# A change to a kernel

A Trainium2 kernel in Tile. Each change is traced through the code before it is run; then its result is given, and at the end why.

## The inputs

From the reference program:

~~~python
D_MODEL = 1024
BATCH = 1
SEQ = 256
DEPTH = 2
CHUNK = 64
Q_BLOCK = 128
MLA_HEADS = 8
MLA_NOPE = 64
MLA_ROPE = 32
MLA_V = 64
MLA_Q_RANK = 256
MLA_KV_RANK = 128
ROPE_THETA = 10000.0
CONV_GROUPS = 4
CONV_GROUP_WIDTH = 64
CONV_CH = CONV_GROUPS * CONV_GROUP_WIDTH
CONV_WIDTH = 3
SB_HEADS = 4
SB_HEAD_DIM = 64
SB_WIDTH = SB_HEADS * SB_HEAD_DIM
D_MIX = MLA_HEADS * MLA_V + CONV_CH + SB_WIDTH
IN_SIZES = (MLA_Q_RANK, MLA_KV_RANK, MLA_ROPE,
            CONV_CH, CONV_CH, CONV_CH,
            SB_WIDTH, SB_WIDTH, SB_WIDTH)
IN_COLS = sum(IN_SIZES)
IN_SPLITS = tuple(int(v) for v in np.cumsum(IN_SIZES)[:-1])
PEER_HEADS = 8
PEER_N_KEYS = 128
PEER_N_EXPERTS = PEER_N_KEYS * PEER_N_KEYS
PEER_D_KEY = 256
PEER_HALF = PEER_D_KEY // 2
PEER_TOPK = 16
PEER_TOKEN_BLOCK = 128
LN_EPS = 1e-5
RMS_EPS = 1e-6
DEEPNORM_ALPHA = (2.0 * DEPTH) ** 0.25
DEEPNORM_BETA = (8.0 * DEPTH) ** -0.25
NEG_INF = -1e30
GRID_W = 64
CTX_LEN = 256
HEAD_DIM = 64
N_Q_HEADS = 8
def setup_inputs(seed=0):
    out = dict(first_inputs(seed))
    for name, value in second_inputs(seed + 1).items():
        if name != "x":
            out[name + "_2"] = value
    return out
def setup_inputs(seed=0):
    import zlib
    import numpy as np
    out = dict(_drawn_inputs(seed))
    spreads = {}
    factors = {'q_norm_g': 8.0,
     'kv_norm_g': 8.0,
     'norm_pre_mix_2': 2.801,
     'norm_post_mix_2': 2.749,
     'norm_post_ffn_2': 2.94,
     'sink_2': 64.0}
    for name, (base, spread) in spreads.items():
        noise = np.random.default_rng([zlib.crc32(name.encode()), seed]).standard_normal(out[name].shape)
        drawn = base * np.exp(spread * noise) if base else spread * noise
        out[name] = __import__('jax').numpy.asarray(drawn.astype(out[name].dtype))
    for name, factor in factors.items():
        out[name] = (out[name] * factor).astype(out[name].dtype)
    return out
~~~

## The kernel

This version passes the check below. Parts that the changes do not touch are left out, as marked.

~~~python
import math
from contextlib import ExitStack, contextmanager
from functools import partial
import numpy as np
import concourse.bass as bass
import concourse.tile as tile
from concourse import mybir
from concourse._compat import with_exitstack
import concourse._compat as _compat
def _quiet(msg, *args, **kwargs):
    pass
_compat.warn_once_per_call_stack = _quiet
# ... lines 13 to 22 left out
OP = mybir.AluOpType
# ... lines 24 to 26 left out
S, D, L = 256, 1024, 2
KB = D // 128
# ... lines 29 to 42 left out
def _consts():
    p = np.arange(128)[:, None]
    c = np.arange(128)[None, :]
    cols = []
# ... lines 47 to 59 left out
    ph = np.full((128, 1), math.pi / 2)
# ... lines 61 to 71 left out
    return np.concatenate(cols, axis=1)
def _consts2():
    cols = []
# ... lines 75 to 80 left out
    for nm, m in (("CN", np.cos(ang) / 128.0), ("SN", -np.sin(ang) / 128.0)):
# ... lines 82 to 84 left out
    for nm, m in (("C64", np.cos(a64)), ("S64", np.sin(a64))):
# ... lines 86 to 112 left out
    return np.concatenate(cols, axis=1)
CONST1 = _consts()
CONST2 = _consts2()
def _layout(inp):
# ... lines 117 to 120 left out
    def cols(v, nb):
        return v.reshape(v.shape[:-1] + (nb, 128)).swapaxes(-1, -2)
# ... lines 123 to 142 left out
    small = [cols(g["q_norm_g"], 2), cols(g["kv_norm_g"], 1),
# ... lines 144 to 166 left out
def kernel_body(ctx: ExitStack, tc: tile.TileContext, a: dict, out: bass.AP, upto=99):
    nc = tc.nc
    V, SC, T, G, SP = nc.vector, nc.scalar, nc.tensor, nc.gpsimd, nc.sync
    const = ctx.enter_context(tc.tile_pool(name="const", bufs=1))
    small = ctx.enter_context(tc.tile_pool(name="small", bufs=2))
    ring = ctx.enter_context(tc.tile_pool(name="ring", bufs=3))
    dram = ctx.enter_context(tc.tile_pool(name="dram", bufs=1, space=DRAM))
    RAW, NHL = 5, 5
    def pool(name, side=None):
        return tc.tile_pool(name=name, bufs=1, side=side, reuse_waits="tile")
    PP = [None, {}]
    @contextmanager
    def banks(name, **tags):
        old = list(PP)
        with tc.tile_pool(name="ps_" + name, bufs=1, space=PSUM, reuse_waits="tile") as p:
            PP[:] = [p, tags]
            yield
        PP[:] = old
    def bank(shape, name, tag):
        return PP[0].tile(shape, F32, name=name, tag=tag, bufs=PP[1][tag])
# ... lines 187 to 193 left out
    def x_tile():
        return const.tile([128, 2, D], F32, name="x", tag="x8", bufs=1)
    X = [x_tile()]
    def flat(ap):
        return ap.rearrange("p a b -> p (a b)")
    def bcast_row(ap, n):
        return bass.AP(tensor=ap.tensor, offset=ap.offset, ap=[[0, 128], [1, n]])
    def raw_tile(src, shape):
        r = ring.tile([128] + shape, F32, name="raw", tag="raw", bufs=RAW)
        SP.dma_start(r, src)
        return r
    def split(dst_h, dst_l, src):
        SC.activation(dst_h, src, AF.Copy)
        return V.tensor_tensor(dst_l, src, dst_h, op=OP.subtract).ins
    LAST = [None]
    def wtile(src, shape, cuts=None):
        r = raw_tile(src, shape)
        parts = []
        c0 = 0
        for cut in cuts or [shape[0] // 2] * 2:
            sh = [cut] + shape[1:]
            h = ring.tile([128] + sh, F32R, name="wh", tag="wh", bufs=NHL)
            lo = ring.tile([128] + sh, F32R, name="wl", tag="wl", bufs=NHL)
            LAST[0] = split(h, lo, r[:, c0:c0 + cut])
            parts.append((h, lo))
            c0 += cut
        return parts
    def mm3(o, lh, ll, rh, rl, first, last):
        T.matmul(o, lh, rh, start=first, stop=False)
        T.matmul(o, lh, rl, start=False, stop=False)
        T.matmul(o, ll, rh, start=False, stop=last)
    def gemm_t(o, w, hh, hl, n0, n1):
        for k in range(KB):
            wh, wl = w[k // 4]
            mm3(o, wh[:, k % 4], wl[:, k % 4], hh[:, k, n0:n1], hl[:, k, n0:n1], k == 0, k == KB - 1)
    cT2 = const.tile([128, KB, 2, 16], F32, name="cT2")
    c8 = const.tile([128, 24], F32, name="c8")
    SP.dma_start(c8[:, 0:8], a["c1"])
    SP.dma_start(c8[:, 8:24], a["c2"])
    SC.activation(c8, c8, AF.Silu)
    for i in range(2):
        V.tensor_copy(cT2[:, :, i], c8[:, 8 + 8 * i:16 + 8 * i, None].to_broadcast([128, KB, 16]))
    def cvec(blk, k):
        if blk == 1:
            return c8[:, k:k + 1].to_broadcast([128, 32])
        return cT2[:, k]
# ... lines 240 to 250 stand in the diff
        ps = adabank.tile([128, 512], F32, name="adap", tag="ada")
# ... lines 252 to 258 stand in the diff
                T.matmul(ps[32 * q:32 * q + 32, :], cvec(blk, k), r[q // 2][:, 512 * (q % 2):512 * (q % 2) + 512],
                         start=k == 0, stop=k == KB - 1, skip_group_check=True, tile_position=(0, 32 * q))
            yield
        m = bias
        if add is None:
            V.tensor_tensor(m, ps, bias, op=OP.add)
        else:
            V.scalar_tensor_tensor(m, ps, cst(add), bias, op0=OP.add, op1=OP.add)
        ns = 1 if blk == 1 else 2
        rows = [h for h in range(2) if 2 * pair + h in (2, 5)]
        for s in range(ns):
            for h in rows:
                d = dram.tile([1, 1024], F32, name=f"mod{blk}{l}{pair}{s}")
                SP.dma_start(d.rearrange("a (b n) -> (a b) n", b=2), m[16 * s + 64 * h:64 * h + 64:32, :])
                mods[blk, l, 2 * pair + h, s] = d
        ps = adabank.tile([128, 4, 2, 2, 2, 16], F32, name="adat", tag="ada")
        for c in range(4):
            T.transpose(ps[:, c].rearrange("p a b s i -> p (a b s i)"), m[:, 128 * c:128 * c + 128], ident)
        for s in range(ns):
            for h in range(2):
                if h not in rows:
                    t = mcols[:, NC[0]:NC[0] + 8]
                    NC[0] += 8
                    V.tensor_copy(t.rearrange("p (b c) -> p c b", c=4), ps[:, :, h, :, s, 0])
                    mods[blk, l, 2 * pair + h, s] = t
    def mod_cols(blk, l, part, s=0):
        return mods[blk, l, part, s]
    def mod_row(dst, blk, l, part, s=0):
        SP.dma_start(dst, bcast_row(mods[blk, l, part, s], D))
    class Filler:
        def __init__(self, *gens, tied=False):
            self.gens = list(gens)
            self.debt = 0.0
            self.tied = tied
        def run(self, budget=1e9):
            self.debt += budget
            with tc.issue_after(LAST[0]) if self.tied else ExitStack():
                while self.gens and self.debt > 0:
                    try:
                        self.debt -= next(self.gens[0]) or 1.0
                    except StopIteration:
# ... lines 300 to 322 stand in the diff
        return o
# ... lines 324 to 335 stand in the diff
            if kind == "ln":
                SC.activation(xn[:, c], xt[:, c], AF.Identity, scale=r, bias=nb)
            else:
                V.tensor_scalar(xn[:, c], xt[:, c], r, None, op0=OP.mult)
            pt = bank([128, 4, 128], "hTp", tag)
# ... lines 341 to 343 left out
            for j in range(4):
                k = 4 * h + j
                if j % 2:
                    SC.activation(hf[:, k], pt[:, j], AF.Identity, scale=scc[:, k:k + 1], bias=shc[:, k:k + 1])
                else:
                    V.tensor_scalar(hf[:, k], pt[:, j], scc[:, k:k + 1], shc[:, k:k + 1], op0=OP.mult, op1=OP.add)
            k = slice(4 * h, 4 * h + 4)
            split(hh[:, k, t0:t0 + 128], hl[:, k, t0:t0 + 128], hf[:, k])
    Ttab = const.tile([128, S], F32, name="Ttab")
    Tnat = const.tile([128, 2, 64], F32, name="Tnat")
    def rope_tables():
        with pool("rope") as p:
            pi = p.tile([128, S], I32, name="pi")
            SP.dma_start(pi, bcast_row(a["pos"], S))
            an = p.tile([128, S], F32, name="an")
            V.tensor_copy(an, pi)
            V.tensor_scalar(an, an, cst("invf"), None, op0=OP.mult)
            kk = p.tile([128, S], F32, name="kk")
            V.tensor_scalar(kk, an, 1.0 / TWO_PI, MAGIC, op0=OP.mult, op1=OP.add)
            V.tensor_scalar(kk, kk, MAGIC, None, op0=OP.subtract)
            for c in (C1, C2, C3):
                V.scalar_tensor_tensor(an, kk, -c, an, op0=OP.mult, op1=OP.add)
            V.tensor_scalar(an, an, cst("phase"), None, op0=OP.add)
            V.tensor_scalar(kk, an, math.pi, -TWO_PI, op0=OP.is_gt, op1=OP.mult)
            V.tensor_tensor(an, an, kk, op=OP.add)
            V.tensor_scalar(an, an, math.pi, -math.pi, op0=OP.min, op1=OP.max)
            SC.activation(an, an, AF.Sin)
            V.tensor_scalar(Ttab, an, cst("sign"), None, op0=OP.mult)
            V.memset(Ttab[0:64], 1.0)
            pt = bank([128, 2, 128], "ropep", "m")
# ... lines 374 to 387 stand in the diff
            cw = p.tile([128, 9], F32, name="cw")
# ... lines 389 to 396 stand in the diff
            qln = p.tile([128, 2, 384], F32, name="qln")
            krn = p.tile([128, 2, 128], F32, name="krn")
            V.memset(krn, 0.0)
            proj = {n: p.tile([128, 2, S], F32, name="t" + n) for n in ("sq", "sk", "cb", "cc")}
            ph = sth.enter_context(pool(f"mixh{l}"))
            hh = ph.tile([128, KB, S], F32R, name="hh")
            hl = ph.tile([128, KB, S], F32R, name="hl")
            with pool(f"mixx{l}") as px:
                for tb in range(2):
                    make_hT(px, X[0][:, tb], "ln", sc, sh, hh, hl, 128 * tb, "m")
            pat = sth.enter_context(pool(f"mixa{l}"))
            pn = [[bank([128, 512], f"pn{tb}{c}", "m") for c in range(2)] for tb in range(2)]
            for k in range(KB):
                w = wtile(a["w1n"][l, 128 * k:128 * k + 128, :], [672], (416, 256))
                for tb in range(2):
                    t = slice(128 * tb, 128 * tb + 128)
                    for c, n in enumerate((416, 256)):
                        mm3(pn[tb][c][:, :n], hh[:, k, t], hl[:, k, t], w[c][0][:, :n], w[c][1][:, :n],
                            k == 0, k == KB - 1)
            for tb in range(2):
                pq, pv = pn[tb]
                junk = ph.tile([128, 256], F32, name="junk", bufs=2)
                ss = small.tile([128, 2], F32, name="ss2")
                SC.activation(junk, pq[:, 0:256], AF.Square, accum_out=ss[:, 0:1])
                SC.activation(junk[:, :128], pq[:, 256:384], AF.Square, accum_out=ss[:, 1:2])
                v = small.tile([128, 2], F32, name="ve2")
                V.tensor_scalar(v[:, 0:1], ss[:, 0:1], 1.0 / 256, RMS_EPS, op0=OP.mult, op1=OP.add)
                V.tensor_scalar(v[:, 1:2], ss[:, 1:2], 1.0 / 128, RMS_EPS, op0=OP.mult, op1=OP.add)
                ra = ph.tile([128, 2, 32], F32, name="ra", bufs=2)
# ... lines 426 to 430 left out
                r = power(v)
                V.tensor_scalar(qln[:, tb, 0:256], pq[:, 0:256], r[:, 0:1], None, op0=OP.mult)
                V.tensor_scalar(qln[:, tb, 256:384], pq[:, 256:384], r[:, 1:2], None, op0=OP.mult)
                SC.activation(sbv[:, tb], pv[:, 0:256], AF.Copy)
            order = ("cb", "cc", "ch", "sq", "sk")
            def turned(nm):
                i = 2 * order.index(nm)
# ... lines 438 to 444 stand in the diff
            turned("sq")
            turned("sk")
            wuq = pat.tile([128, 2, 8, 128], F32, name="wuq")
            SP.dma_start(wuq.rearrange("p a h c -> p (a h c)"), a["wuq"][l])
            wukv = pat.tile([128, 1024], F32, name="wukv")
            SP.dma_start(wukv, a["wukv"][l])
            lat = pat.tile([128, 3, S], F32, name="lat")
            kT = pat.tile([128, 8, S], F32, name="kT")
            pt = [bank([128, 2, S], f"latT{i}", "m") for i in range(2)]
# ... lines 454 to 460 left out
            SC.activation(kT[64:128, 0:4], krb, AF.Copy)
# ... lines 462 to 464 left out
            for hp in range(4):
# ... lines 466 to 469 left out
                SC.activation(kT[:64, 2 * hp:2 * hp + 2], ps[:64], AF.Copy)
                ps = bank([128, 2, S], "pq", "m")
# ... lines 472 to 476 left out
            for tb in range(2):
                ps = bank([128, 512], "pv", "m")
                T.matmul(ps, lat[:, 2, 128 * tb:128 * tb + 128], wukv[:, 512:1024], start=True, stop=True)
                SC.activation(vm[:, tb], ps, AF.Copy)
            PT = pat.tile([128, 8, 384], F32, name="PT")
            units = [(0, 0, 128), (0, 4, 128), (1, 0, 256), (1, 2, 256), (1, 4, 256), (1, 6, 256)]
            def soft(qb, hs, nk):
                nh = 512 // nk
# ... lines 485 to 491 stand in the diff
                V.tensor_scalar(mx[:, :nh], mx[:, :nh], -MLA_SCALE, None, op0=OP.mult)
                P = pat.tile([128, 512], F32, name="P", bufs=6).rearrange("p (h k) -> p h k", h=nh)
                sm = small.tile([128, 4], F32, name="sm", bufs=6)
                for j in range(nh):
                    SC.activation(P[:, j], ps[:, j], AF.Exp, scale=MLA_SCALE, bias=mx[:, j:j + 1], accum_out=sm[:, j:j + 1])
# ... lines 497 to 504 left out
            for h in range(4):
                pz = bank([128, 384], "pz", "m")
                r = slice(64 * (h % 2), 64 * (h % 2) + 64)
# ... lines 508 to 552 left out
            for s0 in (0, 128, 256):
                pa = bank([128, 4, 128], "pa", "m")
# ... lines 555 to 572 left out
            with banks(f"o{l}", pm=2), pool(f"mixo{l}") as p:
                rows = p.tile([128, 3, D], F32, name="rows1")
                mod_row(rows[:, 0], 1, l, 2)
                for i in range(2):
                    SP.dma_start(rows[:, 1 + i], bcast_row(a["rows1"][l, i], D))
                pm = [bank([128, 2, 512], f"pm{tb}", "pm") for tb in range(2)]
                korder = (4, 5, 0, 1, 2, 3, 6, 7)
                def out_mm(i, k, tb, w):
                    t = slice(128 * tb, 128 * tb + 128)
                    for n in range(2):
                        mm3(pm[tb][:, n], catH[:, k, t], catL[:, k, t], w[n][0], w[n][1], i == 0, i == KB - 1)
                kept = []
                for i, k in enumerate(korder):
                    w = p.tile([128, 2, 2, 512], F32R, name=f"wok{i}")
                    r = raw_tile(a["wo"][l, 128 * k:128 * k + 128, :], [1024])
                    for n in range(2):
                        split(w[:, n, 0], w[:, n, 1], r[:, 512 * n:512 * n + 512])
                    kept.append((i, k, [(w[:, n, 0], w[:, n, 1]) for n in range(2)]))
# ... lines 591 to 605 stand in the diff
            for tb in range(2):
                make_hT(p, X[0][:, tb], "ln", sc, sh, hh, hl, 128 * tb, "g")
            xd = dram.tile([2, 128, D], F32, name=f"xd{l}")
            for tb in range(2):
                SP.dma_start(xd[tb], X[0][:, tb])
            pk = p.tile([128, 16, 128], F32, name="pk")
            SP.dma_start(flat(pk), a["pk"][l])
# ... lines 613 to 615 left out
            def top16(v, ix, src):
                tmp = p.tile([128, 128], F32, name="ttmp", bufs=2)[:, :src.shape[-1]]
# ... lines 618 to 678 left out
            def top_first(b4, tb):
                for blk in range(4 * b4, 4 * b4 + 4):
                    top16(tk[tb]["v"][:, blk // 2, blk % 2], tk[tb]["ix"][:, blk // 2, blk % 2], s[tb][:, blk])
                    yield 1.0
            def scores(blk, q, pss):
                for tb in range(2):
                    T.matmul(pss[tb][:, blk % 4], q[:, 128 * tb:128 * tb + 128], pk[:, blk], start=True, stop=True)
            fl = Filler(tied=True)
            prev = None
            for b4 in range(4):
                pss = [bank([128, 4, 128], f"pss{tb}", "g") for tb in range(2)]
                for j in range(4):
                    blk = 4 * b4 + j
                    pq = bank([128, S], "pwq", "a")
                    gemm_t(pq, wtile(a["wq"][l, blk], [KB, 128]), hh, hl, 0, S)
                    q = p.tile([128, S], F32, name="pqT", bufs=3)
                    SC.activation(q, pq, AF.Copy)
                    if prev:
# ... lines 697 to 702 stand in the diff
                    SC.activation(s[tb][:, 4 * b4:4 * b4 + 4], pss[tb], AF.Copy)
                    fl.gens.append(top_first(b4, tb))
            gab = const.tile([128, 2, 4, S], F32, name="gab", tag="x8", bufs=1)
            def experts(j):
                ga = gab[:, j // 4 % 2]
                ps = bank([128, 2, S], "pact", "a")
                for c in range(2):
                    gemm_t(ps[:, c], wtile(a["U"][l, j + c], [KB, 128]), hh, hl, 0, S)
                SC.activation(ga[:, j % 4:j % 4 + 2], ps, AF.Gelu)
                if j % 4 == 2:
                    SC.dma_start(spill[:, j - 2:j + 2], ga)
            fl.gens += [stage2(0), stage2(1)]
            j = 0
            while fl.gens:
# ... lines 717 to 730 stand in the diff
                    for i in range(2):
                        c = t + i0 + i
                        if i:
                            V.tensor_scalar(AB[:, 1, i], iota, idxT[:, 1, c:c + 1], idxT[:, 2, c:c + 1], op0=OP.is_equal, op1=OP.mult)
                        else:
                            V.tensor_scalar(AB[:, 1, i], iota, idxT[:, 1, c:c + 1], None, op0=OP.is_equal)
# ... lines 737 to 743 stand in the diff
        while j < 128:
            experts(j)
            fl.run(0.7 * 128 / n)
            j += 2
# ... lines 748 to 796 stand in the diff
            k2 = p0.tile(list(CONST2.shape), F32, name="k2")
            SP.dma_start(k2, a["k2c"])
            xc = p0.tile([128, 2, D], F32, name="xc")
            for tb in range(2):
                SP.dma_start(xc[:, tb], a["ctx"][tb])
            def c2(n):
                return cst(n, k2)
            cosT, sinT = c2("cosT"), c2("sinT")
            sm2 = p0.tile([128, L, 16], F32, name="sm2")
            sink = p0.tile([128, L, 8], F32, name="sinkt")
            for l in range(L):
                SP.dma_start(sm2[:, l], a["small2"][l])
# ... lines 809 to 815 stand in the diff
        def cols(l, s, part, g0, nm):
            gs = p0.tile([128, KB], F32, name=f"{nm}gs{l}{s}")
            V.tensor_tensor(gs, mod_cols(2, l, part + 1, s), sm2[:, l, g0:g0 + 8], op=OP.mult)
            return gs, mod_cols(2, l, part, s)
        def proj_out(p, s, src, nkt, mh, ml, gpart, row, tags=("mix", "gpr", "jk"), keep=None, jkp=None):
            ssq = [small.tile([128, 2], F32, name=f"sq{tb}") for tb in range(2)]
            gpr = p.tile([128, 2, D], F32, name="gpr", tag=tags[1])
            gr, pr = gpr[:, 0], gpr[:, 1]
            SP.dma_start(pr, bcast_row(row, D))
            mod_row(gr, 2, l, gpart, s)
            V.tensor_tensor(gr, gr, pr, op=OP.mult)
            ps = [[bank([128, 512], "po", "m") for tb in range(2)] for n in range(2)]
            def mul(n, kt, tb, w):
                t = slice(128 * tb, 128 * tb + 128)
                for c in range(2):
                    k = 2 * kt + c
                    mm3(ps[n][tb], mh[:, k, t], ml[:, k, t], w[c][0][:, 0], w[c][1][:, 0], k == 0, k == 2 * nkt - 1)
# ... lines 833 to 835 left out
            def tail(tb):
                ss = small.tile([128, 1], F32, name="ss")
# ... lines 838 to 843 left out
            mixs = p.tile([128, 2, 2, 512], F32, name="mix", tag=tags[0])
            for n in range(2):
                ws = []
                for kt in range(nkt):
                    if keep and n:
                        w = keep.tile([128, 2, 2, 512], F32R, name=f"kw{kt}")
                        r = raw_tile(src[n, kt], [2, 512])
                        for c in range(2):
                            split(w[:, c, 0], w[:, c, 1], r[:, c])
                        ws.append([(w[:, c, 0:1], w[:, c, 1:2]) for c in range(2)])
                        continue
                    w = wtile(src[n, kt], [2, 512])
                    for tb in range(2):
                        mul(n, kt, tb, w)
                for tb in range(2):
                    for kt, w in enumerate(ws):
                        mul(n, kt, tb, w)
                    square(n, tb)
# ... lines 862 to 881 stand in the diff
        uT = pq.tile([128, 4, 512 if both else 256], F32, name="uT2")
        vn = pq.tile([128, 4, 128], F32, name="vn2")
        M12 = pq.tile([128, 4, 2, 128], F32, name="M12")
        with pool(f"pp{l}") as p:
            wf = p.tile([128, 256], F32, name="wf")
            SP.dma_start(wf, a["wf2"][l])
            V.memset(M12, 0.0)
            for i, nm in enumerate(("C64", "S64")):
                ps = bank([128, 4, 64], "pM", "m")
                T.matmul(ps, c2(nm), wf, start=True, stop=True)
                for h in range(2):
                    r = slice(64 * h, 64 * h + 64)
                    V.tensor_copy(M12[r, :, i, 64 * h:64 * h + 64], ps[r])
            def project(b, hs):
                w = wtile(a["w2t"][l, b], [KB, 128])
                for s, (hh, hl) in hs.items():
                    ps = bank([128, 256], "pw2", "m")
# ... lines 899 to 910 left out
            def finish(b, s, t, sb):
# ... lines 912 to 917 left out
                for kv in range(2) if b == 4 else (None,):
                    dst = qT[:, b, t] if kv is None else kT[:, kv, t]
                    src = sb
                    if kv is not None:
                        src = bank([128, 256], "pdup", "m")
                        T.matmul(src, c2(f"dup{kv}"), sb, start=True, stop=True)
                    if s == 1:
                        SC.activation(dst, src, AF.Copy)
                        continue
                    pr = bank([128, 256], "prot", "m")
                    T.matmul(pr, c2("rot" if kv is None else f"rotdup{kv}"), sb, start=True, stop=True)
                    r = p.tile([128, 256], F32, name="rt", bufs=3)
                    V.tensor_tensor(r, pr, sinT, op=OP.mult)
                    V.tensor_tensor(dst, src, cosT, op=OP.mult)
# ... lines 932 to 957 stand in the diff
                for qb in range(2):
                    nk = 512 if s == 0 else 256
                    k0 = 512 - nk
                    nkb = nk // 128
                    t0 = 256 * s + 128 * qb
                    po = bank([128, 4, 128], "po", "o")
                    for h2 in range(4):
                        kv = h2 // 2
                        ps = bank([128, 2, 512], "psc", "s")
                        for j in range(2):
                            r = slice(64 * j, 64 * j + 64)
                            T.matmul(ps[:, j, :nk], qT[r, h2, t0:t0 + 128], kT[r, kv, k0:512], start=True, stop=True)
                        if s == 0:
                            c = slice(128 - 128 * qb, 256 - 128 * qb)
                            V.tensor_tensor(ps[:, :, c], ps[:, :, c],
                                            c2(f"mask{qb}")[:, None, :].to_broadcast([128, 2, 128]), op=OP.add)
                        sk = sink[:, 2 * h2:2 * h2 + 2]
# ... lines 975 to 1002 left out
                    split(mh[:, 0:4, 128 * qb:128 * qb + 128], ml[:, 0:4, 128 * qb:128 * qb + 128], po)
                Y = p.tile([128, 2, 4, 2, 128], F32, name="Y")
                for nb in range(2):
                    py = bank([128, 4, 256], "py", "s")
# ... lines 1007 to 1010 left out
                for g2 in range(2):
                    pf = bank([128, 2, 256], "pf", "t")
                    for j in range(2):
                        for i, (nb, cs) in enumerate(((0, 0), (0, 1), (1, 0), (1, 1))):
                            m = c2(("CN", "SN")[cs])[:, 256 * nb:256 * nb + 256]
# ... lines 1016 to 1021 stand in the diff
        order = (1, 0) if both else (0,)
        H, act, fp = {}, {}, {}
        strt = ExitStack()
        stp = ExitStack()
        sto = ExitStack()
        def tops(s, hp):
            H[s] = [hp.tile([128, KB, S], F32R, name=f"f{i}{s}", tag=f"f{i}") for i in range(2)]
            cs = cols(l, s, 3, 8, "f")
            for tb in range(2):
                make_hT(fx, xs[s][:, tb], "rms", cs[0], cs[1], *H[s], 128 * tb, "m", 1)
        if both:
            fh = strt.enter_context(pool(f"ffh{l}", side="right"))
            fx = strt.enter_context(pool(f"ffx{l}", side="right"))
        po = sto.enter_context(pool(f"po{l}", side="right"))
        for s in order:
# ... lines 1037 to 1043 stand in the diff
        tops(order[0], fh)
        fa1 = stp.enter_context(pool(f"ffa{l}"))
        act[order[0]] = [fa1.tile([128, FB, S], F32R, name=f"a{i}") for i in range(2)]
        if both:
            fh0 = stp.enter_context(pool(f"ffg{l}"))
            sta = ExitStack()
            fa0 = sta.enter_context(pool(f"ffb{l}", side="right"))
            act[0] = [fa0.tile([128, FB, S], F32R, name=f"b{i}") for i in range(2)]
        for s in order:
            for f in range(FB):
                pg = bank([128, S], "pg", "m")
                gemm_t(pg, wtile(a["wg"][l, f], [KB, 128]), *H[s], 0, S)
                pu = bank([128, S], "pu", "m")
                gemm_t(pu, wtile(a["wu"][l, f], [KB, 128]), *H[s], 0, S)
                sg = fx.tile([128, S], F32, name="sg", bufs=2)
                SC.activation(sg, pg, AF.Silu)
                V.tensor_tensor(sg, sg, pu, op=OP.mult)
                split(act[s][0][:, f], act[s][1][:, f], sg)
                if s and f == FB - 6:
                    tops(0, fh0)
        nxt = None
        for s in order[::-1]:
            proj_out(fh, s, a["wd"][l], FB // 2, *act[s], 5, a["rows2"][l, 1], ("f0", "f1", "xn"), jkp=fx)
            if both and s == 0:
                sta.close()
# ... lines 1069 to 1100 stand in the diff
    for n, v in arrays.items():
        a[n] = nc.dram_tensor(f"in_{n}_dram", v.shape, mybir.dt.from_np(v.dtype), kind="ExternalInput").ap()
    out = nc.dram_tensor("out_0_dram", (1, S, D), F32, kind="ExternalOutput").ap()
    with tile.TileContext(nc) as tc:
        kernel_body(tc, a, out, upto)
def kernel(**inputs):
    import concourse.bacc as bacc
    from concourse.bass_utils import run_bass_kernel_spmd
# ... lines 1109 to 1113 left out
~~~

## The check

Each version is built for the chip and then run in the instruction-level simulator with its race detector on. The run must end, and the outputs must be finite and agree with the reference within bounds. A version can fail by a data race, a semaphore race, a deadlock, NaN or inf, wrong values, a read of memory that it has not written, or a refusal by the build. The simulator fills memory that was never written with NaN and refuses most reads of bytes that still belong to an earlier tile. Tile gives a tile its slot at its first write; tiles of one tag take their slots in the order in which the code first writes them, while other ready work may be reordered; a deadlock over slots is found when the kernel is built.

## Change 1, to the kernel above

~~~diff
--- before.py
+++ after.py
@@ -240,11 +240,11 @@
     mods = {}
     mcols = const.tile([128, 192], F32, name="mcols")
     NC = [0]
-    def ada(blk, l, pair, rp=None):
+    def ada(blk, l, pair, rp, bufs=4):
         w, b = (a["ada1"], a["adab1"]) if blk == 1 else (a["ada2"], a["adab2"])
         n0 = 2048 * pair
         add = [["addhi", "addhi"], ["addlo", None], ["addall", "addlo"]][pair][blk - 1]
-        bias = ring.tile([128, 512], F32, name="abias", bufs=1)
+        bias = rp.tile([128, 512], F32, name="abias", bufs=1)
         for q in range(4):
             row = b[l, n0 + 512 * q:n0 + 512 * (q + 1)]
             SP.dma_start(bias[32 * q:32 * q + 32], bass.AP(tensor=row.tensor, offset=row.offset, ap=[[0, 32], [1, 512]]))
@@ -252,7 +252,7 @@
         for k in range(KB):
             r = []
             for h in range(2):
-                t = (rp or ring).tile([128, 1024], F32, name="adaw" if rp else "raw", bufs=4 if rp else RAW)
+                t = rp.tile([128, 1024], F32, name="adaw", bufs=bufs)
                 SP.dma_start(t, w[l, 128 * k:128 * k + 128, n0 + 1024 * h:n0 + 1024 * h + 1024])
                 r.append(t)
             for q in range(4):
@@ -300,23 +300,23 @@
                         self.gens.pop(0)
             if not self.gens:
                 self.debt = 0.0
-    def power(var):
-        r = small.tile(list(var.shape), F32, name="rstd", tag=f"rstd{var.shape[-1]}")
+    def power(var, u=""):
+        r = small.tile(list(var.shape), F32, name="rstd", tag=f"rstd{var.shape[-1]}{u}")
         G.tensor_tensor(r, var, cst("half").to_broadcast(list(var.shape)), op=OP.pow)
         return r
-    def ln_stats(xt):
-        st = small.tile([128, 2, 6], F32, name="st")
+    def ln_stats(xt, u=""):
+        st = small.tile([128, 2, 6], F32, name="st" + u)
         for h in range(2):
             V.bn_stats(st[:, h], xt[:, 512 * h:512 * h + 512])
-        mv = small.tile([128, 2], F32, name="mv")
+        mv = small.tile([128, 2], F32, name="mv" + u)
         V.bn_aggr(mv, st)
-        v = small.tile([128, 1], F32, name="ve")
+        v = small.tile([128, 1], F32, name="ve" + u)
         V.tensor_scalar(v, mv[:, 1:2], LN_EPS, None, op0=OP.add)
-        return mv[:, 0:1], power(v)
-    def rms_from(ss, n):
-        v = small.tile([128, 1], F32, name="ve")
+        return mv[:, 0:1], power(v, u)
+    def rms_from(ss, n, u=""):
+        v = small.tile([128, 1], F32, name="ve" + u)
         V.tensor_scalar(v, ss, 1.0 / n, RMS_EPS, op0=OP.mult, op1=OP.add)
-        return power(v)
+        return power(v, u)
     def neg_mul(m, r):
         o = small.tile([128, 1], F32, name="nm")
         V.scalar_tensor_tensor(o, m, -1.0, r, op0=OP.mult, op1=OP.mult)
@@ -324,12 +324,12 @@
     def make_hT(work, xt, kind, scc, shc, hh, hl, t0, tag, bufs=2):
         xn = work.tile([128, D], F32, name="xn", tag="xn", bufs=bufs)
         if kind == "ln":
-            m, r = ln_stats(xt)
+            m, r = ln_stats(xt, "h")
             nb = neg_mul(m, r)
         else:
-            ss = small.tile([128, 1], F32, name="ss")
+            ss = small.tile([128, 1], F32, name="ssh")
             SC.activation(xn, xt, AF.Square, accum_out=ss)
-            r = rms_from(ss, D)
+            r = rms_from(ss, D, "h")
         hf = work.tile([128, KB, 128], F32, name="hf", bufs=bufs)
         for h in range(2):
             c = slice(512 * h, 512 * h + 512)
@@ -374,14 +374,33 @@
             for tb in range(2):
                 T.transpose(pt[:, tb], Ttab[:, 128 * tb:128 * tb + 128], ident)
             V.tensor_copy(Tnat, pt[:, :, 64:128])
-    def resid_ln(w, tb, ps, gate, lg, lb):
-        t = w.tile([128, D], F32, name="rl", bufs=2)
+    def resid_ln(w, tb, ps, gate, lg, lb, t=None):
+        if t is None:
+            t = w.tile([128, D], F32, name="rl", bufs=2)
         V.tensor_tensor(t, flat(ps), gate, op=OP.mult)
         V.scalar_tensor_tensor(t, X[0][:, tb], ALPHA, t, op0=OP.mult, op1=OP.add)
         m, r = ln_stats(t)
         V.scalar_tensor_tensor(t, t, m, lg, op0=OP.subtract, op1=OP.mult)
         V.scalar_tensor_tensor(X[0][:, tb], t, r, lb, op0=OP.mult, op1=OP.add)
+    AHEAD = []
     def mixer(l):
+        sta = ExitStack()
+        ap = sta.enter_context(pool(f"ada{l}"))
+        if l == 0:
+            for tb in range(2):
+                SP.dma_start(X[0][:, tb], a["x"][tb])
+            with banks("first", m=1):
+                rope_tables()
+            Filler(ada(1, 0, 0, ap)).run()
+            ex = Filler(ada(1, 0, 1, ap), ada(1, 0, 2, ap))
+        else:
+            AHEAD[:] = [sta, None]
+            yield
+            yield
+            ex = Filler(ada(1, 1, 1, ap), ada(1, 1, 2, ap))
+            ex.run(9.0)
+            yield
+        pace = len(ex.gens) / 2.0
         stp = ExitStack()
         stp.enter_context(banks(f"m{l}", m=7))
         with pool(f"mix{l}") as p:
@@ -389,8 +408,6 @@
             SP.dma_start(cw, a["small1"][l])
             sh, sc = mod_cols(1, l, 0), mod_cols(1, l, 1)
             sth = ExitStack()
-            adar = sth.enter_context(pool(f"adar{l}", side="right"))
-            ex = Filler(ada(1, l, 1, adar), ada(1, l, 2, adar))
             catH = p.tile([128, KB, S], F32R, name="catH")
             catL = p.tile([128, KB, S], F32R, name="catL")
             sbv = p.tile([128, 2, 256], F32, name="sbv")
@@ -438,7 +455,7 @@
                 ps = bank([128, 2, S], nm, "m")
                 for j in range(2):
                     gemm_t(ps[:, j], wtile(a["w1t"][l, i + j], [KB, 128]), hh, hl, 0, S)
-                    ex.run(1.0)
+                    ex.run(pace)
                 if nm in proj:
                     SC.activation(proj[nm], ps, AF.Copy)
                 return ps
@@ -485,7 +502,7 @@
                 ps = bank([128, nh, nk], "ps", "m")
                 for j in range(nh):
                     T.matmul(ps[:, j], qT[:, hs + j, 128 * qb:128 * qb + 128], kT[:, hs + j, 0:nk], start=True, stop=True)
-                ex.run(1.0)
+                ex.run(pace)
                 V.memset(ps[0:64, :, nk - 64:nk], NEG)
                 mx = small.tile([128, 4], F32, name="mx")
                 V.tensor_reduce(mx[:, :nh], ps, axis=AX.X, op=OP.max)
@@ -591,15 +608,22 @@
                 for tb in range(2):
                     for i, k, w in kept:
                         out_mm(i, k, tb, w)
+                ex = Filler(ada(1, 1, 0, ap) if l == 0 else ada(2, 0, 0, ap))
+                ex.run(8.0)
                 for tb in range(2):
                     resid_ln(p, tb, pm[tb], rows[:, 0], rows[:, 1], rows[:, 2])
-    def peer(l, extra):
+        AHEAD[:] = [sta, ex]
+    def peer(l, nxt):
+        sta, ex = AHEAD
         st = ExitStack()
         st.enter_context(banks(f"pa{l}", a=4, g=3))
-        pa = st.enter_context(pool(f"peer{l}"))
-        hh = pa.tile([128, KB, S], F32R, name="hh")
-        hl = pa.tile([128, KB, S], F32R, name="hl")
-        idxT = pa.tile([128, 3, S], F32, name="idxT")
+        stpa = ExitStack()
+        pa = stpa.enter_context(pool(f"peer{l}", side="right"))
+        hh = pa.tile([128, KB, S], F32R, name="hh", tag="ha")
+        hl = pa.tile([128, KB, S], F32R, name="hl", tag="hb")
+        NAB = 2
+        side = pa.tile([128, 768 + 512 * NAB], F32, name="side", tag="c")
+        idxT = side[:, 0:768].rearrange("p (a s) -> p a s", a=3)
         spill = dram.tile([128, 128, S], F32, name=f"spill{l}")
         with pool(f"topk{l}") as p:
             sh, sc = mod_cols(1, l, 3), mod_cols(1, l, 4)
@@ -697,6 +721,8 @@
                         scores(*prev)
                     prev = (blk, q, pss)
                     fl.run(1.8)
+                    if blk == 3:
+                        ex.run()
                 scores(*prev)
                 prev = None
                 for tb in range(2):
@@ -717,14 +743,16 @@
                 experts(j)
                 fl.run(2.5)
                 j += 2
-        stg = ExitStack()
-        gp = stg.enter_context(pool(f"gates{l}", side="right"))
-        Gt = gp.tile([128, S, 128], F32, name="Gt")
+        sta.close()
+        stg = [ExitStack(), ExitStack()]
+        Gt = [stg[i].enter_context(pool(f"gates{l}{i}", side=[None, "right"][i])).tile([128, S, 64], F32, name=f"Gt{i}")
+              for i in range(2)]
         def gates():
             for t in range(0, S, 4):
                 ps = bank([128, 4, 128], "pG", "g")
                 for i0 in (0, 2):
-                    AB = pa.tile([128, 2, 2, 128], F32, name="AB", bufs=2)
+                    n = 768 + 512 * ((t + i0) // 2 % NAB)
+                    AB = side[:, n:n + 512].rearrange("p (a b c) -> p a b c", a=2, b=2)
                     u = slice(t + i0, t + i0 + 2)
                     V.tensor_tensor(AB[:, 0], iota[:, None, :].to_broadcast([128, 2, 128]),
                                     idxT[:, 0, u, None].to_broadcast([128, 2, 128]), op=OP.is_equal)
@@ -737,7 +765,8 @@
                             SC.activation(AB[:, 1, i], AB[:, 1, i], AF.Copy, scale=idxT[:, 2, c:c + 1])
                         T.matmul(ps[:, i0 + i], AB[:, 0, i], AB[:, 1, i], start=True, stop=True)
                     if i0:
-                        SC.activation(Gt[:, t:t + 4], ps, AF.Copy)
+                        SC.activation(Gt[0][:, t:t + 4], ps[:, :, 0:64], AF.Copy)
+                        V.tensor_copy(Gt[1][:, t:t + 4], ps[:, :, 64:128])
                     yield 0.7
         fl.gens.append(gates())
         n = (128 - j) // 2
@@ -748,49 +777,53 @@
         fl.run()
         st.close()
         stb = ExitStack()
-        stb.enter_context(banks(f"pb{l}", acc=2))
-        with pool(f"peerb{l}") as p:
-            acc = [bank([128, 2, 512], f"acc{tb}", "acc") for tb in range(2)]
-            rows = p.tile([128, 1, D], F32, name="rows2")
-            ahead = []
-            last = None
-            def spilled(j):
-                W = p.tile([128, 2, S], F32, name="W", bufs=4)
-                SP.dma_start(W, spill[:, j:j + 2])
-                ahead.append(W)
-            for j in (0, 2, 4):
-                spilled(j)
-            for j in range(0, 128, 2):
-                W = ahead.pop(0)
-                if j + 6 < 128:
-                    spilled(j + 6)
-                with tc.issue_after(last) if last else ExitStack():
-                    V.tensor_tensor(W, W, Gt[:, :, j:j + 2].rearrange("p t j -> p j t"), op=OP.mult)
-                WH = p.tile([128, 2, S], F32R, name="WH", bufs=2)
-                WL = p.tile([128, 2, S], F32R, name="WL", bufs=2)
-                last = split(WH, WL, W)
-                v = []
-                for c in range(2):
-                    v.append(wtile(a["V"][l, :, j + c, :], [1024]))
-                for c, tb in ((0, 0), (0, 1), (1, 0), (1, 1)) if j < 126 else ((0, 0), (1, 0), (0, 1), (1, 1)):
-                    t = slice(128 * tb, 128 * tb + 128)
-                    for n in range(2):
-                        mm3(acc[tb][:, n], WH[:, c, t], WL[:, c, t], *v[c][n], j + c == 0, j + c == 127)
-                if j % 12 == 0:
-                    extra.run(1.0)
-                if j == 100:
-                    extra.run()
-                    mod_row(rows[:, 0], 1, l, 5)
-                    X[0] = x_tile()
-                    for tb in range(2):
-                        SP.dma_start(X[0][:, tb], xd[tb])
-            stg.close()
-            with pool(f"peerc{l}", side="right") as pr:
-                gb = pr.tile([128, 2, D], F32, name="gb2")
-                for i in range(2):
-                    SP.dma_start(gb[:, i], bcast_row(a["rows1"][l, 2 + i], D))
+        stb.enter_context(banks(f"pb{l}", acc=2, m=3))
+        acc = [bank([128, 2, 512], f"acc{tb}", "acc") for tb in range(2)]
+        Ws = pa.tile([128, 4, 2, S], F32, name="Ws", tag="ha")
+        WHL = pa.tile([128, 2, 2, 2, S], F32R, name="WHL", tag="hb")
+        stl = ExitStack()
+        last = None
+        def spilled(j):
+            SP.dma_start(Ws[:, j // 2 % 4], spill[:, j:j + 2])
+        for j in (0, 2, 4):
+            spilled(j)
+        for j in range(0, 128, 2):
+            W = Ws[:, j // 2 % 4]
+            if j + 6 < 128:
+                spilled(j + 6)
+            with tc.issue_after(last) if last else ExitStack():
+                V.tensor_tensor(W, W, Gt[j // 64][:, :, j % 64:j % 64 + 2].rearrange("p t j -> p j t"), op=OP.mult)
+            WH, WL = WHL[:, j // 2 % 2, 0], WHL[:, j // 2 % 2, 1]
+            last = split(WH, WL, W)
+            v = []
+            for c in range(2):
+                v.append(wtile(a["V"][l, :, j + c, :], [1024]))
+            for c, tb in ((0, 0), (0, 1), (1, 0), (1, 1)) if j < 126 else ((0, 0), (1, 0), (0, 1), (1, 1)):
+                t = slice(128 * tb, 128 * tb + 128)
+                for n in range(2):
+                    mm3(acc[tb][:, n], WH[:, c, t], WL[:, c, t], *v[c][n], j + c == 0, j + c == 127)
+            if j == 30:
+                X[0] = x_tile()
                 for tb in range(2):
-                    resid_ln(pr, tb, acc[tb], rows[:, 0], gb[:, 0], gb[:, 1])
+                    SP.dma_start(X[0][:, tb], xd[tb])
+            if j == 62:
+                stg[0].close()
+                next(nxt)
+                lb = stl.enter_context(pool(f"lb{l}")).tile([128, D], F32, name="lb")
+            if j == 70:
+                rows = pa.tile([128, 2, D], F32, name="rows2", tag="c")
+                mod_row(rows[:, 0], 1, l, 5)
+                for i, r in enumerate((rows[:, 1], lb)):
+                    SP.dma_start(r, bcast_row(a["rows1"][l, 2 + i], D))
+            if j == 100:
+                next(nxt)
+        stg[1].close()
+        rl = pa.tile([128, 2, D], F32, name="rl2", tag="ha")
+        for tb in range(2):
+            resid_ln(None, tb, acc[tb], rows[:, 0], rows[:, 1], lb, rl[:, tb])
+        stl.close()
+        next(nxt)
+        stpa.close()
         stb.close()
     def second():
         with pool("b2") as p0:
@@ -809,7 +842,7 @@
                 SP.dma_start(sink[:, l], bcast_row(a["sink"][l], 8))
             pre = None
             for l in range(L):
-                pre = second_layer(l, p0, xc, c2, cosT, sinT, sm2, sink[:, l], pre)
+                pre = yield from second_layer(l, p0, xc, c2, cosT, sinT, sm2, sink[:, l], pre)
     def second_layer(l, p0, xc, c2, cosT, sinT, sm2, sink, pre):
         both = l == 0
         xs = (X[0], xc)
@@ -862,20 +895,27 @@
                     if n:
                         tail(tb)
         def turn_in(p, s, cs, nm, bufs, px=None):
-            hh = p.tile([128, KB, S], F32R, name=f"{nm}h{s}")
-            hl = p.tile([128, KB, S], F32R, name=f"{nm}l{s}")
+            hh, hl = [p.tile([128, KB, S], F32R, name=f"{nm}{i}{s}", tag=f"{nm}{i}") for i in range(2)]
             for tb in range(2):
                 make_hT(px or p, xs[s][:, tb], "rms", cs[0], cs[1], hh, hl, 128 * tb, "m", bufs)
             return hh, hl
+        if both:
+            stc = ExitStack()
+            pc = stc.enter_context(pool("ctx"))
+            yield
+            h1 = turn_in(pc, 1, cols(l, 1, 0, 0, "a"), "a", 2)
+            yield
         stm = ExitStack()
         stq = ExitStack()
-        stq.enter_context(banks(f"q{l}", m=7))
+        if not both:
+            stq.enter_context(banks(f"q{l}", m=7))
         pm = stm.enter_context(pool(f"m{l}", side="left" if both else "right"))
         mixT = {}
-        for s in (1, 0) if both else (0,):
-            mixT[s] = [pm.tile([128, KB, S], F32R, name=f"mix{s}{i}") for i in range(2)]
+        def mix_tiles(s):
+            mixT[s] = [pm.tile([128, KB, S], F32R, name=f"mix{s}{i}", tag=f"mix{s}{i}") for i in range(2)]
+        if both:
+            mix_tiles(1)
         stu = ExitStack()
-        pl = stu.enter_context(pool(f"l{l}"))
         pq = stu.enter_context(pool(f"q{l}"))
         qT = pq.tile([128, 4, 512 if both else 256], F32, name="qT2")
         kT = pq.tile([128, 2, 512], F32, name="kT2")
@@ -932,26 +972,30 @@
                     V.tensor_tensor(dst, dst, r, op=OP.add)
             later = []
             if both:
-                h1 = turn_in(p, 1, cols(l, 1, 0, 0, "a"), "a", 2)
                 for b in (4, 5, 0, 1, 2, 3, 6, 7, 8, 9):
                     project(b, {1: h1})
-                h0 = turn_in(p, 0, cols(l, 0, 0, 0, "a"), "a", 2)
+                yield
+                stq.enter_context(banks(f"q{l}", m=7))
+                h0 = turn_in(pm, 0, cols(l, 0, 0, 0, "a"), "mix0", 2, pc)
                 for b in (4, 5, 0, 1, 2, 3, 6, 7, 8, 9):
                     project(b, {0: h0})
             else:
                 h0, sth0 = pre
                 for b in (0, 1, 2, 3, 6, 7, 8, 9):
                     project(b, {0: h0})
-                h1 = turn_in(pl, 1, cols(l, 1, 0, 0, "a"), "a", 2, p)
+                h1 = turn_in(pm, 1, cols(l, 1, 0, 0, "a"), "mix0", 2, p)
                 for b in (4, 5):
                     project(b, {0: h0, 1: h1})
             while later:
                 later.pop()()
+            mix_tiles(0)
         stq.close()
+        sta = ExitStack()
+        ap = sta.enter_context(pool(f"adb{l}", side="right"))
         if both:
-            ex = Filler(ada(2, 0, 1), ada(2, 0, 2), ada(2, 1, 0))
+            ex = Filler(ada(2, 0, 1, ap), ada(2, 0, 2, ap), ada(2, 1, 0, ap))
         else:
-            ex = Filler(ada(2, 1, 1), ada(2, 1, 2))
+            ex = Filler(ada(2, 1, 1, ap), ada(2, 1, 2, ap))
         with pool(f"at2{l}") as p, banks(f"at{l}", s=2, t=2, o=1):
             for s in (1, 0) if both else (0,):
                 mh, ml = mixT[s]
@@ -1016,6 +1060,7 @@
                             T.matmul(pf[:, j], Y[:, nb, 2 * g2 + j, cs], m, start=i == 0, stop=i == 3)
                     split(mh[:, 4 + 2 * g2:6 + 2 * g2], ml[:, 4 + 2 * g2:6 + 2 * g2], pf)
             ex.run()
+        sta.close()
         stu.close()
         stf = ExitStack()
         stf.enter_context(banks(f"f{l}", m=7))
@@ -1037,7 +1082,9 @@
             proj_out(po, s, a["wo2"][l], 4, *mixT[s], 2, a["rows2"][l, 0], keep=None if both else po)
         sto.close()
         stm.close()
-        if not both:
+        if both:
+            stc.close()
+        else:
             sth0.close()
             fh = strt.enter_context(pool(f"ffh{l}", side="right"))
             fx = strt.enter_context(pool(f"ffx{l}", side="right"))
@@ -1069,32 +1116,31 @@
                 sth = ExitStack()
                 sth.callback(strt.close)
                 ph = sth.enter_context(pool("first1", side="right"))
-                nxt = turn_in(ph, 0, cols(1, 0, 0, 0, "a"), "a", 1), sth
+                nxt = turn_in(ph, 0, cols(1, 0, 0, 0, "a"), "a", 1, fx), sth
         stp.close()
         if not both:
             strt.close()
         stf.close()
         return nxt
-    with banks("first", m=1):
-        with pool("adar", side="right") as rp:
-            Filler(ada(1, 0, 0, rp)).run()
-        for tb in range(2):
-            SP.dma_start(X[0][:, tb], a["x"][tb])
-        rope_tables()
     done = 0
     def finish():
         for tb in range(2):
             SP.dma_start(out[0, 128 * tb:128 * tb + 128, :], X[0][:, tb])
+    gens = [mixer(0), mixer(1), second()]
     for l in range(L):
-        mixer(l)
+        for _ in gens[l]:
+            pass
         done += 1
         if done >= upto:
+            AHEAD[0].close()
             return finish()
-        peer(l, Filler(ada(1, 1, 0) if l == 0 else ada(2, 0, 0)))
+        peer(l, gens[l + 1])
         done += 1
         if done >= upto:
+            AHEAD[0].close()
             return finish()
-    second()
+    for _ in gens[2]:
+        pass
     finish()
 def build(nc, arrays, upto=99):
     a = {}
~~~

### Trace

1. Hunks in order.
- `ada`: `abias` and `adaw` now come from a passed pool `rp`; ring keeps only `raw`, `wh`, `wl`.
- `power`, `ln_stats`, `rms_from`, `make_hT`: small tags gain the suffix `h`.
- `resid_ln`: optional `t`.
- `mixer`: a generator, with left pool `ada{l}`, list `AHEAD`, variable `pace`, and the start-up loads moved inside.
- End of `mixer`: `ex.run(8.0)` for the next ada.
- `peer`: `pa` on the right, tags `ha`, `hb`, `c`; `idxT` and `AB` are views of `side`; `Gt` is cut into two tiles; phase b uses `Ws`, `WHL`, `rl`, `lb` and calls `next(nxt)` three times; PSUM `acc=2, m=3`.
- `second_layer`: pool `ctx`, yields, `mix_tiles`, h tiles on mix slots, pool `adb{l}`, `stc`.
- Driver: three generators.

2. `ada` accounting. Each call yields 8 times at cost 1.0, and its tail runs on the ninth `next`. For l=0, `pace = 2/2.0 = 1.0`; `turned` gives 5*2 = 10 calls and `soft` gives 6, the same 16 units as before. For l=1, `ex.run(9.0)` takes 8 steps of `ada(1,1,1)`, then its tail at the StopIteration, then one step of `ada(1,1,2)`. `len(ex.gens)` is 1 and pace 0.5, so 16 calls give 8 more `next`s: 7 steps and the tail. For l=0 the last tail depends on a drain that is not printed; neither that line nor the unit count is altered, and the parts that `peer` reads are unchanged.

3. Who writes the mods before a read? `ex = Filler(ada(1, 1, 0, ap) if l == 0 else ada(2, 0, 0, ap))` with `run(8.0)` leaves the tail pending; `ps` keeps the single ada bank and `m` keeps `abias`. `if blk == 3: ex.run()` finishes it in `peer`, and no other `ada` starts between. Then `sta.close()` comes after the topk pool has closed. Parts 0 and 1 of (1,1) are there when `mixer(1)` reaches `mod_cols`; those of (2,0) are there at `h1 = turn_in(...)`, called at j=100. This closes.

4. Does `sta, ex = AHEAD` pick the right pool? `mixer(0)` ends with `AHEAD[:] = [sta, ex]`, and `peer(0)` unpacks it before `next(nxt)` overwrites the list at j=62. `mixer(1)` writes it again at its end. Correct.

5. `side` has 768+1024 = 1792 floats. In `gates`, t=0 gives n=768 and, at i0=2, n=1280; t=4 repeats 768; t=252 gives 126%2=0 and 127%2=1. The greatest end is 1792. Views are disjoint from `idxT`, which is `[0:768]`. Reuse of a view is write-after-read on one tile, which Tile orders. `n` is local to the generator, so the outer `n = (128 - j) // 2` survives.

6. `Gt`: `ps[:, :, 0:64]` goes through ScalarE and `ps[:, :, 64:128]` through VectorE, from one bank. The Trainium skill (PSUM) says two engines reading the same bank and quadrant at once collide. Both reads are of one tensor `ps`, whose same-bank accesses by two engines Tile serializes. Is the index right? j=0 reads `Gt[0][..., 0:2]`, j=62 reads `Gt[0][..., 62:64]`, j=64 reads `Gt[1][..., 0:2]`, j=126 reads 62:64. `stg[0].close()` comes after the j=62 multiply. Right.

7. Slot chains in `pa`. `hh` is 8*256*4 = 8192 bytes; `Ws` is 4*2*256*4 = 8192; `rl` is 8192. `WHL` is 8192 as well. Last reads of `hh` are in `experts`, drained before `spilled(0)`. Ring of four: at j=0 the fills are slots 0, 1, 2, then j+6=6 goes to slot 3; at j=2, `spilled(8)` goes to slot 0, whose split at j=0 is already in program order. At j=120, `spilled(126)` uses 63%4=3. `WHL` alternates at 0 and 1; the write at j=4 waits for j=0's matmuls. `rows` in tag `c` starts at j=70, after every gate. No later tile is needed to release an earlier one, so no slot cycle appears.

8. Does `xs = (X[0], xc)` capture a stale tile? `second_layer` starts at j=62, and `X[0] = x_tile()` runs at j=30. It is the tile that `resid_ln` writes. `h0` reads it only after the third yield, after `resid_ln`. `mixer(1)` reads `X[0]` only after its own third yield. `gab` shares `x8`, and its last spill DMA precedes j=30.

9. `resid_ln(None, tb, acc[tb], rows[:, 0], rows[:, 1], lb, rl[:, tb])`: part 5 to `rows[:,0]`, `rows1` 2 to `rows[:,1]`, 3 to `lb`. All are written before the read, in the old roles of gate, `gb[:,0]`, `gb[:,1]`.

10. Pool nesting. Left in `peer(1)`: `b2`, `ctx`, then `lb`; `stl.close()` precedes the third `next`, which opens `m0`, `q0`, `pp0`. Right: `pa`, then `gates1`, closed in reverse. At j=100 `ctx` grows while `lb` is above it; `sg = fx.tile` after `fa0` opens on the right is the same kind of late request, and sizing is deferred to scheduling. Afterwards `pp0`, `at2`, `stu`, `stm`, `stc` close in order; `adb` closes before `po` opens.

11. PSUM. Phase b: acc 2*2 + m 3 + ada 1 = 8 banks. `turn_in` and `project` with s=1 name tag `m`, present in `pb`. After `stb.close()`, `banks(q0, m=7)` opens before any further `bank`. Does `later` keep a `pb` bank? `finish` takes `sb`, a matmul operand, which has to be SBUF; the line that queues it is left out.

12. Tags `mix00`, `mix01`: `turn_in(pm, 0, ..., "mix0", 2, pc)` and `mix_tiles(0)` share slots, both 8192 bytes. The `project` calls on `h0` all come before `mix_tiles(0)`, so `h0` is dead by the first write of `mixT[0]`. `mixT[1]` is on `mix10` and `mix11`. In layer 1 `h1` takes the `mix0` slots in the same manner. `h0` of `first1` uses `fx` for work, and `fx` stays open because `strt` closes after it.

13. Space at `gates`: before, 131072 + 23552 plus ring with `abias`, 43008, is 197632 bytes. Now 131072 + 24576 + 40960 = 196608. New `h` small tags add a few hundred bytes, so this place gets no worse.

14. Space in layer 0's `at2`: `ctx` (h 16384, xn 8192, hf 8192 = 32768) and `adb0` (2048 + 16384 = 18432) are both new there. With ring 40960, mix 32768, printed q tiles 26624 and `xc` 8192 that is 159744. Printed const tiles are 11616, giving 171360. `Y` adds 8192, giving 179552. `k2`, CONST1 and the softmax tiles are left out, so the total cannot be formed; about 33 KB of roughly 208 KiB remains for them. This place is tight and stays open. In `mixo0`, printed tiles sum to 30784 + 86016 + 18432 + 40960 + 11616 = 187808, also under the limit.

15. Weighing. Values, aliasing, tile lifetimes and generator order all close. The riskiest new access is `xs` capturing `X[0]` inside a running `peer(1)`, closed by `X[0] = x_tile()` at j=30 and by the yield before `h0`. The remaining danger is a space refusal in layer 0's attention, which the printed lines do not establish. The forecast is a pass.

Verdict before the run: it passes the check (chance of passing: 71 in 100).

### Result

The version passed the check.

## Why change 1 passed

A near version deadlocked:

~~~text
DeadlockException: Deadlock detected!
Tile gab_13634 (needed by I-13704, InstActivation from kernel.py::737) is waiting for a slot of tag 'x8' of pool 'const' (bufs=1); all of that tag's slots are held by x_10000.
Tile pact_13977 (needed by I-13988, InstMatmult from kernel.py::222) is waiting for a slot of tag 'a' of pool 'ps_pa1' (bufs=4); all of that tag's slots are held by pact_13635, pact_13723, pact_13806, pact_13894.
Tile wh_14073 (needed by I-14075, InstActivation from kernel.py::206) is waiting for a slot of tag 'wh' (without tag= or offset=, a tile's tag is its name) of pool 'ring' (bufs=5); all of that tag's slots are held by wh_13980, wh_13984, wh_14014, wh_14018, wh_14069.
[cut]
~~~

From that version to this one:

~~~diff
--- before.py
+++ after.py
@@ -803,4 +803,8 @@
                 for n in range(2):
                     mm3(acc[tb][:, n], WH[:, c, t], WL[:, c, t], *v[c][n], j + c == 0, j + c == 127)
+            if j == 30:
+                X[0] = x_tile()
+                for tb in range(2):
+                    SP.dma_start(X[0][:, tb], xd[tb])
             if j == 62:
                 stg[0].close()
@@ -812,7 +816,4 @@
                 for i, r in enumerate((rows[:, 1], lb)):
                     SP.dma_start(r, bcast_row(a["rows1"][l, 2 + i], D))
-                X[0] = x_tile()
-                for tb in range(2):
-                    SP.dma_start(X[0][:, tb], xd[tb])
             if j == 100:
                 next(nxt)
~~~

The easiest break is the capture `xs = (X[0], xc)` in `second_layer`. In `peer(1)`, `next(nxt)` at j=62 starts `second()`, whose first segment runs this line while `peer` is still in its V loop. `xs[0]` must by then be the tile that `resid_ln` will write. `X[0] = x_tile()` at j=30 ensures that.

The near version made that tile at j=70, so `xs[0]` kept the previous x tile, whose contents had already gone to `xd`. `turn_in(pm, 0, ...)` reads `xs[0]` after `peer(1)`, so that old tile stayed live to that point. `gab` needs its slot much earlier: both carry tag `x8` with `bufs=1`. The message says this: `gab_13634` waits for `x8`, held by `x_10000`, and the blocked `pact` tiles are in pool `ps_pa1`, which is `peer(1)`. The `wh` wait is likely a consequence.

The deciding rule comes from the code and the message: a slot is freed only after its tile's last access, and here that access sits behind the waiting tile. `peer(0)` was likely safe in both versions, since the first segments of `mixer(1)` do not touch `X`. The old kernel called `second()` only after both peers, so the capture saw the final tile.

On a chip. No chip run of this version is shown, and a pass in the simulator leaves that open.

The trace in hindsight. The forecast was right. Step 8 decided it: it put the capture at j=62 against `x_tile()` at j=30, and step 15 ranked that first. It asked only about a stale tile; the near run shows the late order ends earlier, as a slot deadlock on `x8`.

Step 13 holds: "131072 + 24576 + 40960 = 196608". Tag `c` takes the size of its largest tile, `rows2` with 8192 bytes and not `side` with 7168, so `pa` holds 3 * 8192 = 24576 bytes.

Step 10's "sizing is deferred to scheduling" was a guess about the builder. Steps 2, 11 and 14 leaned on left-out lines; the pass settles the open space doubt of step 14 and the bank doubt of step 11 for the build.

To carry over. When a generator is advanced inside another phase, check each Python reference it captures against the line that rebinds it: a capture before the rebinding keeps the old tile live, and with a one-slot tag that can deadlock an earlier tile as well as give stale data.
